# A change to a kernel

A Trainium2 kernel in raw Bass. Each change is traced through the code before it is run; then its result is given, and at the end why.

## The inputs

From the reference program:

~~~python
D_MODEL = 1024
BATCH = 1
SEQ = 512
DEPTH = 1
DEC_BATCH = 8
DEC_SEQ = 8
PAST_LEN = 2048
PAGE_SIZE = 128
A_GROUPS = ((128, 1), (512, 4), (2048, 16))
A_N_GROUPS = 3
A_HEADS = 8
A_HEAD_DIM = 64
A_WIDTH = A_HEADS * A_HEAD_DIM
A_STEPS = 128
A_BLOCK = 128
B_CHUNK = 128
B_GROUPS = 8
B_WIDTH = D_MODEL
B_GROUP_DIM = B_WIDTH // B_GROUPS
MOE_GROUPS = 4
MOE_EXPERTS_PER_GROUP = 4
MOE_EXPERTS = MOE_GROUPS * MOE_EXPERTS_PER_GROUP
MOE_TOP_K = 2
MOE_HIDDEN = 512
EPS = 1e-6
IN_COLS = 3 * A_N_GROUPS * A_WIDTH + 2 * B_WIDTH + 2 * D_MODEL
kernel_name = 'hybrid_dilated_attn_sgu_hmoe_step'
_drawn_inputs = setup_inputs
def setup_inputs(seed: int = 0) -> dict:
    key = jax.random.key(seed)
    ks = iter(jax.random.split(key, 40))
    def nrm(shape, scale):
        return jax.random.normal(next(ks), shape, jnp.float32) * scale
    L, D = DEPTH, D_MODEL
    x_prompt = nrm((BATCH, SEQ, D), 1.0)
    x_sample = nrm((DEC_BATCH, DEC_SEQ, D), 1.0)
    cache_kv_w128 = nrm((L, DEC_BATCH, min(A_GROUPS[0][0], PAST_LEN), 2, A_HEADS, A_HEAD_DIM), 1.0)
    cache_kv_w512 = nrm((L, DEC_BATCH, min(A_GROUPS[1][0], PAST_LEN), 2, A_HEADS, A_HEAD_DIM), 1.0)
    cache_kv_w2048 = nrm((L, DEC_BATCH, min(A_GROUPS[2][0], PAST_LEN), 2, A_HEADS, A_HEAD_DIM), 1.0)
    c_prompt = nrm((BATCH, D), 1.0)
    c_sample = nrm((DEC_BATCH, D), 1.0)
    return {
        'x_prompt': x_prompt,
        'x_sample': x_sample,
        'cache_kv_w128': cache_kv_w128,
        'cache_kv_w512': cache_kv_w512,
        'cache_kv_w2048': cache_kv_w2048,
        'c_prompt': c_prompt,
        'c_sample': c_sample,
        'w_ada': nrm((L, D, 6 * D), 0.5 * D ** -0.5),
        'b_ada': nrm((L, 6 * D), 0.02),
        'norm1_g': 1.0 + nrm((L, D), 0.05),
        'norm2_g': 1.0 + nrm((L, D), 0.05),
        'w_in': nrm((L, D, IN_COLS), D ** -0.5),
        'sgu_ln_g': 1.0 + nrm((L, B_WIDTH), 0.05),
        'sgu_ln_b': nrm((L, B_WIDTH), 0.02),
        'sgu_w': jnp.tril(nrm((L, B_GROUPS, B_CHUNK, B_CHUNK), B_CHUNK ** -0.5)),
        'sgu_b': 1.0 + nrm((L, B_GROUPS, B_CHUNK), 0.1),
        'w_pa': nrm((L, A_WIDTH, D), A_WIDTH ** -0.5),
        'w_pb': nrm((L, B_WIDTH, D), B_WIDTH ** -0.5),
        'w_o': nrm((L, D, D), D ** -0.5),
        'w_route_group': nrm((L, D, MOE_GROUPS), D ** -0.5),
        'b_route_group': nrm((L, MOE_GROUPS), 0.01),
        'w_route_expert': nrm((L, MOE_GROUPS, D, MOE_EXPERTS_PER_GROUP), D ** -0.5),
        'b_route_expert': nrm((L, MOE_GROUPS, MOE_EXPERTS_PER_GROUP), 0.01),
        'w_gate': nrm((L, MOE_EXPERTS, D, MOE_HIDDEN), D ** -0.5),
        'w_up': nrm((L, MOE_EXPERTS, D, MOE_HIDDEN), D ** -0.5),
        'w_down': nrm((L, MOE_EXPERTS, MOE_HIDDEN, D), MOE_HIDDEN ** -0.5),
        'normf_g': 1.0 + nrm((D,), 0.05),
        'w_ada_final': nrm((D, 2 * D), 0.5 * D ** -0.5),
        'b_ada_final': nrm((2 * D,), 0.02),
    }
def setup_inputs(seed=0):
    import zlib
    import numpy as np
    out = dict(_drawn_inputs(seed))
    spreads = {}
    factors = {'cache_kv_w128': 5.943,
     'cache_kv_w512': 2.905,
     'norm2_g': 3.394,
     'sgu_ln_b': 2.753,
     'sgu_b': 4.274,
     'b_route_group': 8.0,
     'b_route_expert': 8.0,
     'cache_kv_w2048': 4.329}
    for name, (base, spread) in spreads.items():
        noise = np.random.default_rng([zlib.crc32(name.encode()), seed]).standard_normal(out[name].shape)
        drawn = base * np.exp(spread * noise) if base else spread * noise
        out[name] = __import__('jax').numpy.asarray(drawn.astype(out[name].dtype))
    for name, factor in factors.items():
        out[name] = (out[name] * factor).astype(out[name].dtype)
    return out
~~~

## The kernel

This version passes the check below. Parts that the changes do not touch are left out, as marked.

~~~python
from contextlib import ExitStack
import numpy as np
import concourse.bass as bass
from concourse import mybir
F32 = mybir.dt.float32
F32R = mybir.dt.float32r
U32 = mybir.dt.uint32
ALU = mybir.AluOpType
ACT = mybir.ActivationFunctionType
AX = mybir.AxisListType
P = 128
D = 1024
KD = D // P
SEQ, NB, NT = 512, 8, 8
NS = NB * NT
TILES = 5
ROWS = [P] * 4 + [NS]
TOK = SEQ + NS
H, DH = 8, 64
AW = H * DH
# ... lines 21 to 23 left out
CH = 512
E_ALL, FF = 16, 512
# ... lines 26 to 29 left out
SLOTS = 4
SLOT = 4096
# ... lines 32 to 35 left out
KEYS = STEPS + NT
KT_SLOTS = 10
QUADS = ((0, 1), (1, 5), (5, 9), (9, 13))
WORK = 14936
OW = AW + 16
# ... lines 41 to 44 left out
    at = 0
# ... lines 46 to 57 left out
    def put(name, rows, a):
        c[:rows, CST[name][0]:CST[name][1]] = a
# ... lines 60 to 115 left out
def copy_keys(tp, KT, kTs, wait_keys_read):
    def copy(eng, unit, b, x):
        u, n = tp.first[f"kt{b}x{x}"], XT * b + x
        dst = KT[:, n % KT_SLOTS, :, :]
# ... lines 120 to 127 left out
        src = tp.bank(u).rearrange("p (k n) -> p k n", k=4)
# ... lines 129 to 133 left out
class Ring:
# ... lines 135 to 137 left out
        self.users, self.first = [], {}
        self.turn, self.at, self.before = list(range(len(banks))), [], []
    def stage(self, name, uses, user):
        self.first[name] = len(self.users)
        self.users += [user] * uses
        for _ in range(uses):
            b = self.turn.pop(0)
            self.turn.append(b)
            earlier = [m for m, used in enumerate(self.at) if used == b]
            self.before.append(earlier[-1] if earlier else None)
            self.at.append(b)
    def rotate(self, turn):
        self.turn = list(turn)
    def bank(self, m):
        return self.banks[self.at[m]]
    def wait_empty(self, pe, m):
        if self.before[m] is not None:
            self.wait_emptied(pe, self.before[m])
    def wait_emptied(self, eng, m):
        user = self.users[m]
        eng.wait_ge(self.emptied[user], self.users[:m + 1].count(user))
    def wait_filled(self, eng, m):
        eng.wait_ge(self.filled, m + 1)
    def done(self, m):
        return self.emptied[self.users[m]]
def build(nc, t, out):
    ctx = ExitStack()
    with ctx:
# ... lines 166 to 171 left out
        MIX0 = HT0 + 2 * KD * TOK
        WK0 = MIX0 + TILES * D
        KEPT0 = WK0 + WORK
        STAT0 = KEPT0 + 768 * 2 + 1536 + 2304
        base = -(-nc.sbuf_base // 32) * 32
        arena = ctx.enter_context(nc.sbuf_tensor("arena", [P, STAT0 + 672], F32))
        cst = ctx.enter_context(nc.sbuf_tensor("cst", [P, CONST_W], F32))
        kept, stat = arena[:, KEPT0:STAT0], arena[:, STAT0:STAT0 + 672]
        psum = ctx.enter_context(nc.psum_tensor("psum", [P, 8, CH], F32))
# ... lines 181 to 191 left out
        def at(start, *shape):
            return shaped(arena[:, start:start + int(np.prod(shape))], shape)
        laid = {}
        def part(start, *shape):
            n = int(np.prod(shape))
            if (start, n) not in laid:
                laid[start, n] = nc.alloc_sbuf_tensor_at(f"part_{start}_{n}", [P, n], F32R, offset=base + 4 * start)
            return shaped(laid[start, n][:, :], shape)
        def parts(start, lo_start, *shape):
            return part(start, *shape), part(lo_start, *shape)
        def slot(n):
            return at((n % SLOTS) * SLOT, SLOT)
        def half_slot(n):
            first = (n % SLOTS) * SLOT
            return at(first, 4, CH), *parts(first + HALF, first, 4, CH)
        hT, hT_lo = parts(HT0, HT0 + KD * TOK, KD, TOK)
        h4_raw = at(HT0, KD, TOK)[:, :, SEQ:TOK]
        h4, h4_lo = parts(KEPT0, KEPT0 + KD * NS, KD, NS)
        mix = at(MIX0, TILES, D)
        mixc = at(MIX0, KD, SEQ)
# ... lines 212 to 218 stand in the diff
        h_raw = shaped(nc.alloc_sbuf_tensor_at("h_raw", [P, KD * TOK], F32, offset=base + 4 * (HT0 + KD * TOK))[:, :], (KD, TOK))
        lng, lnb = at(WK0 + 5120, D), at(WK0 + 6144, D)
        x0 = at(WK0 + 7168, TILES, D)
        obT, obT_lo = parts(WK0, KEPT0, KD, TOK)
        ob4_raw = at(WK0, KD, TOK)[:, :, SEQ:TOK]
# ... lines 224 to 241 left out
        KT = at(MIX0, KT_SLOTS, 4, KEYS)
        om = at(MIX0 + 5440, AW)
        pT01, pT2, pTn = at(MIX0 + 5952, 2, P), at(MIX0 + 6208, 2, P), at(MIX0 + 6464, P)
        ssc = at(MIX0 + 6592, 2, 3, KEYS)
        sbias = at(MIX0 + 7408, 3, KEYS)
# ... lines 247 to 263 stand in the diff
        lgT, fold = kept[:, 1416:1416 + TILES * P], kept[:, 2568:2588]
        hot = [kept[:, a:a + TILES * P].rearrange("p (i n) -> p i n", i=TILES) for a in (0, 3072, 1200)]
        slot_hot = stat[:, 592:595].bitcast(U32)
        ssa, ssb, vara = stat[:, 176:181], stat[:, 181:186], stat[:, 186:191]
        brt = stat[:, 312:332]
# ... lines 269 to 290 left out
        earlier, nth = rt(780, TILES + 1, 16), rt(880, TILES, 16)
# ... lines 292 to 294 left out
        TAIL0 = MOE_SLOTS * SLOT
        xg = at(TAIL0, 2, D)
        yb = at(TAIL0 + 2 * D, 2, D)
        acT, acT_lo = parts(TAIL0 + 4 * D, TAIL0 + 4 * D + CH, 4, P)
# ... lines 299 to 311 stand in the diff
        bns = stat[:, 176:236].rearrange("p (i n) -> p i n", i=TILES)
        mv = stat[:, 240:250].rearrange("p (i n) -> p i n", i=TILES)
        nmin = stat[:, 176:208].rearrange("p (i h) -> p i h", i=4)
# ... lines 315 to 317 left out
        slot_in = [sem(f"slot_in{i}") for i in range(SLOTS)]
        mm_filled, mm_act, mm_dve = sem("mm_filled"), sem("mm_act"), sem("mm_dve")
        tp_filled, tp_act, tp_dve = sem("tp_filled"), sem("tp_act"), sem("tp_dve")
# ... lines 321 to 370 left out
        mm = Ring([psum[:, b, :] for b in range(5)], mm_filled, mm_act, mm_dve)
        ada_bank = psum[:, 5, :]
        tp = Ring([psum[:, b, :] for b in (6, 7, 5)], tp_filled, tp_act, tp_dve)
# ... lines 374 to 404 left out
        for b in range(NB + 2):
# ... lines 406 to 411 left out
            if b >= 2:
                tp.stage(f"ot{b - 2}", 1, "act")
            if b == NB:
                mm.stage("ga0", TILES, "act")
                tp.stage(f"pt{b - 1}", 1, "dve")
# ... lines 417 to 425 stand in the diff
        tp.stage("mix", 2, "dve")
        mm.stage("wo", 2 * TILES, "dve")
        Z_ORDER = [z for i in range(TILES + 2) for z in ([(i, 0)] if i < TILES else []) + ([(i - 2, 1)] if i >= 2 else [])]
        tp.stage("z", 2 * TILES, "act")
        mm.stage("lgT", TILES - 1, "act")
# ... lines 431 to 441 left out
        w_in, w_ada, w_adaf = t["w_in"][0], t["w_ada"][0], t["w_ada_final"]
        ADA_COLS = 4 * CH
        ada = [(w_ada, t["b_ada"][0], G) for G in range(3)] + [(w_adaf, t["b_ada_final"], 0)]
        QKV = 3 * 3 * AW
        stream, S0 = [], {}
        slot_last = []
        split = []
        def put(name, last, *srcs):
            S0.setdefault(name, []).extend(range(len(stream), len(stream) + len(srcs)))
            stream.extend(srcs)
            slot_last.extend(last)
            split.extend([False] * len(srcs))
        def put_chunks(name, last, w, js, between=None):
            for j, pair_ in zip(js, last):
                for m, h in zip(pair_, halves(w, j)):
                    put(name, [m], h)
                    split[-1] = True
                if between is not None:
                    put_ada(between, 2, 2)
        def paired(name, j):
            return name != "wo" and (name, j) not in (("v", 0), ("gb", 0))
        def columns_first(name):
            return name[0] == "q" or name in ("gb", "pb", "ga0", "ga1")
# ... lines 465 to 470 stand in the diff
        def quarters(m):
            return [(mm.bank(m)[64 * q:64 * q + NS, 256 * q:256 * q + 256], slice(256 * q, 256 * q + 256)) for q in range(2)]
        ada_at = [[] for _ in ada]
        def put_ada(G, count, together=1):
            w, _, col = ada[G]
# ... lines 476 to 496 left out
        for b in range(NB + 1):
            if b < NB:
                kv_slots(b, 0, [("kt", tp.first[f"kt{b}x{x - 1}"]) for x in (CLS0[2], XT)])
            if b == NB:
# ... lines 501 to 508 stand in the diff
        for n, src in enumerate(stream):
            totals[n % SLOTS] += 16 * (len(src) if isinstance(src, list) else 1)
# ... lines 511 to 517 stand in the diff
            if g == 0:
                return ap[:, i * P:(i + 1) * P]
            return ap[:, i:SEQ:4]
# ... lines 521 to 523 left out
        def rounds_of(eng):
            tp.wait_emptied(eng, tp.first["pos"])
            return eng.value_load(rounds_u[0:1, 0:1], min_val=1, max_val=EROWS // CAP)
        def prime(eng, count, *sems):
            for s in sems:
                eng.sem_inc(s, count)
        block = ctx.enter_context(nc.Block())
        def wait_slot_read(eng, n):
            last = slot_last[n]
            if isinstance(last, tuple):
                eng.wait_ge(ada_read if last[0] == "ada" else tp_filled, last[1] + 1)
            else:
                eng.wait_ge(mm_filled, last + 1)
        def wait_samples_read(eng, n):
            if n in lead_of:
                name, j, half = lead_of[n]
                if half == 0:
# ... lines 541 to 546 stand in the diff
            if quad == 3:
                eng.wait_ge(mm_filled, mm.first[f"ss{b}"] + 1)
            else:
                eng.wait_ge(kt_read, 3 * b + quad + 1)
        def store_rows(eng, G):
            eng.wait_ge(ada_out, G + 1)
            for j in range(4):
                r, at_ = 4 * (G - 1) + j, 32 * j
                cols = slice((r % 6) * CH, (r % 6 + 1) * CH)
                eng.dma_start(modp[r // 6:r // 6 + 1, cols], row_a[at_:at_ + 1, :]).then_inc(row_out, 16)
                eng.dma_start(mods[r // 6].rearrange("(b t) n -> b t n", t=NT)[:, :, cols],
                              row_a[at_ + 1:at_ + 9, :].unsqueeze(1).to_broadcast([NB, NT, CH])).then_inc(row_out, 16)
        def load_modulation(eng, norm):
            eng.wait_ge(row_out, 32 * (8, 12)[norm])
            for v, which in enumerate((2, 0, 1)):
                cols = slice(v * D, (v + 1) * D)
                eng.dma_start(mod[:, which, 0, :], modp[norm:norm + 1, cols].partition_broadcast(P)).then_inc(mod_in[norm], 16)
                eng.dma_start(mod[0:NS, which, 1, :], mods[norm, :, cols]).then_inc(mod_in[norm], 16)
        @block.sync
        def _(sp):
            sp.dma_start(x0[:, 0:4, :], t["x_prompt"][0].rearrange("(i p) d -> p i d", p=P)).then_inc(x_in, 16)
            sp.dma_start(x0[0:NS, 4, :], t["x_sample"].rearrange("b t d -> (b t) d")).then_inc(x_in, 16)
            for n, src in enumerate(stream):
                if n >= SLOTS:
                    wait_slot_read(sp, n - SLOTS)
                if split[n]:
                    sp.dma_start(half_slot(n)[0], src).then_inc(slot_in[n % SLOTS], 16)
                else:
                    for part_, a in src if isinstance(src, list) else [(slice(0, src.shape[1]), src)]:
                        dst = slot(n).rearrange("p (k n) -> p k n", n=a.shape[-1])[:, part_, :]
                        sp.dma_start(dst, a).then_inc(slot_in[n % SLOTS], 16)
# ... lines 578 to 580 left out
            def load(w, e, at_, h):
                src = w[bass.ds(e, 1)] if at_ < 4 else w[bass.ds(e, 1), :, h * CH:(h + 1) * CH]
                src = src.rearrange("a (k p) n -> p (a k) n", p=P)
# ... lines 584 to 590 stand in the diff
            for h in range(2):
                load(t["w_down"][0], 0, 4, h)
            sp.wait_ge(mm_filled, mm.first["lgT"] + TILES - 1)
# ... lines 594 to 617 left out
            for i in range(TILES):
                sp.wait_ge(y_done, i + 1)
                dst = out["y_prompt"][i * P:(i + 1) * P, :] if i < 4 else out["y_sample"]
# ... lines 621 to 623 left out
        def _(pool):
# ... lines 625 to 628 left out
            def load_biases(dst, G, signal):
                _, b, col = ada[G]
# ... lines 631 to 672 left out
            for g in range(3):
# ... lines 674 to 695 left out
                for i in range(4):
                    if g == 2 and i == 3:
                        pool.wait_ge(mm_filled, mm.first["s23"] + 2)
# ... lines 699 to 704 left out
            for g in range(3):
                pool.dma_start(oin[:, :, g * OW:(g + 1) * OW], oscr[g].rearrange("(i p) n -> p i n", p=P)).then_inc(oin_in, 16)
            pool.memset(Qm[:, 2048:4112], 0.0).then_inc(q_zero, 1)
            for b in range(NB):
                if b >= 2:
                    pool.wait_ge(mm_filled, mm.first[f"so{b - 2}"] + 1)
# ... lines 711 to 713 left out
            pool.wait_ge(mm_filled, mm.first[f"ss{NB - 1}"] + 1)
# ... lines 715 to 721 left out
            pool.dma_start(brt[:, 0:4], t["b_route_group"].partition_broadcast(P)).then_inc(rt_in, 16)
            pool.dma_start(brt[:, 4:20], t["b_route_expert"].rearrange("a g e -> a (g e)").partition_broadcast(P)).then_inc(rt_in, 16)
            pool.wait_ge(row_out, 32 * 8)
            pool.dma_start(shift9[0:1, :], modp[0:1, D:2 * D]).then_inc(shift_in, 16)
            pool.dma_start(shift9[1:9, :], mods[0].rearrange("(b t) n -> b t n", t=NT)[:, 0, D:2 * D]).then_inc(shift_in, 16)
            tp.wait_filled(pool, tp.first[f"ot{NB - 1}"])
# ... lines 728 to 734 stand in the diff
                pool.wait_ge(h2_done, i + 1)
                pool.dma_start(h2d[i * P:i * P + ROWS[i], :], hrow[0:ROWS[i], i, :]).then_inc(h2_out, 16)
            pool.wait_ge(gain_used, 1)
            pool.dma_start(gain, t["normf_g"].rearrange("(a n) -> a n", a=1).partition_broadcast(P)).then_inc(gain_in, 16)
            pool.wait_ge(h2_out, 16 * TILES)
            for e in range(3):
# ... lines 741 to 743 left out
                pool.indirect_dma_start(xg[:, e % 2, :], None, h2d, bass.IndirectOffsetOnAxis(
                    ap=slot_hot[:, e:e + 1], axis=0), bounds_check=TOK - 1, oob_is_err=False).then_inc(xg_in[e % 2], 16)
# ... lines 746 to 751 left out
            for par in range(2):
                pool.dma_start(yd[2 * TOK + par:2 * TOK + par + 1, :], h2d[par:par + 1, :]).then_inc(y_out[par], 16)
            pool.wait_ge(tok_out, 16 * 2 * TILES)
            pool.wait_ge(y_zeroed, 16 * (2 * TOK // P))
# ... lines 756 to 758 left out
            def fetch(pair_, par, turned, loads):
                row = ((pair_ % PAIRS) * 2 + par) * EROWS + (pair_ // PAIRS) * CAP
                pool.wait_ge(x_filled, turned)
# ... lines 762 to 797 left out
        def _(pe):
            used = [0]
            def slot_wait(n):
                pe.wait_ge(slot_in[n % SLOTS], slot_total[n])
# ... lines 802 to 808 left out
            def half_wait(n):
                pe.wait_ge(lo_done, halves_to[n])
            last_product = [None]
            def three_passes(out_, hi, lo, w_hi, w_lo, start, stop):
                nc.tensor.matmul(out_, hi, w_hi, start=start, stop=False)
                nc.tensor.matmul(out_, hi, w_lo, start=False, stop=False)
                last_product[0] = nc.tensor.matmul(out_, lo, w_hi, start=False, stop=stop)
            def tally(signal):
                last_product[0].then_inc(signal, 1)
# ... lines 818 to 827 left out
            def project(name, lhs, j, g=0, ahead=(None, None), at_=(1, 1), between=None):
                for half in range(2):
                    tiles = range(4) if paired(name, j) else range(TILES)
                    for i in tiles:
                        if i == at_[half] and ahead[half] is not None:
                            samples_product(*ahead[half], 1 - half)
                        half_product(name, lhs, j, g, half, i)
                        if between is not None:
                            between(half, i)
# ... lines 837 to 1044 left out
            def quad_scores(b, quad):
                m = mm.first[f"ss{b}"]
                x0_, x1_ = QUADS[quad]
                g, first, last = (0, 1, 2, 2)[quad], quad < 3, quad != 2
                cols = slice(g * KEYS, (g + 1) * KEYS)
# ... lines 1050 to 1073 left out
            def attend(b):
# ... lines 1075 to 1092 left out
                ins.then_inc(mm_filled, 1)
# ... lines 1094 to 1102 left out
            for b in range(NB + 2):
# ... lines 1104 to 1115 left out
                if b == NB:
                    for half in range(2):
                        samples_product("ga1", 0, h4_raw, half)
                if 2 <= b <= 5:
# ... lines 1120 to 1129 stand in the diff
                if c == 1:
                    u = tp.first["shift"] + 1
                    pe.wait_ge(rt_in, 16 * 7)
                    tp.wait_emptied(pe, u - 1)
                    tp.wait_empty(pe, u)
                    for k in range(KD):
# ... lines 1136 to 1153 stand in the diff
            nc.tensor.matmul(tp.bank(u)[:, 0:20], c_("selmod", 9)[:, 0:P], shift_lg9, start=True, stop=True)
            nc.tensor.matmul(tp.bank(u)[0:NS, 20:40], c_("selmod", 9)[:, P:P + NS], shift_lg9, start=True, stop=True
                             ).then_inc(tp_filled, 1)
            for i in range(TILES):
# ... lines 1158 to 1164 stand in the diff
                if i == 4:
                    tp.wait_emptied(pe, tp.first["mix"] + 1)
                half_product("wo", None, 0, 0, 0, i)
# ... lines 1168 to 1174 left out
            def routed(i):
                n, bank = ROWS[i], ada_bank
                tp.wait_emptied(pe, tp.first["z"] + Z_ORDER.index((i, 1)))
# ... lines 1178 to 1187 left out
                ins.then_inc(mm_filled if i else lgT_filled, 1)
# ... lines 1189 to 1225 left out
            nc.tensor.matmul(tp.bank(m)[:, 0:80], c_("before"), mask.rearrange("p i e -> p (i e)"), start=True, stop=False)
# ... lines 1227 to 1299 left out
            last = rounds * E_ALL
# ... lines 1301 to 1304 left out
            for i in range(TILES):
# ... lines 1306 to 1311 left out
                for c in range(2):
                    u, cols = psum[0:n, LAST_BANKS[i][c], :], slice(c * CH, (c + 1) * CH)
# ... lines 1314 to 1319 left out
        def _(act):
            steps = [0]
            def own(ins):
                steps[0] += 1
                ins.then_inc(act_step, 1)
                act.wait_ge(act_step, steps[0])
            def empty_samples(m, dst, func, scale=1.0):
                mm.wait_filled(act, m)
                for src, cols in quarters(m):
                    ins = nc.scalar.activation(dst[:, cols], src, func, scale=scale)
                ins.then_inc(mm.done(m), 1)
            def empty(ring, m, dst, n, func, scale=1.0, cols=CH, src=None):
                ring.wait_filled(act, m)
                nc.scalar.activation(dst, ring.bank(m)[0:n, 0:cols] if src is None else src, func,
                                     scale=scale).then_inc(ring.done(m), 1)
            parted = [0]
            def split_to(last):
                for n in range(parted[0], min(last + 1, N_SLOTS)):
                    if split[n]:
                        raw, hi, _ = half_slot(n)
                        act.wait_ge(slot_in[n % SLOTS], slot_total[n])
                        nc.scalar.activation(hi, raw, ACT.Copy).then_inc(hi_done, 1)
                    parted[0] = n + 1
            def turn_hi(first, u, n, dst):
                tp.wait_filled(act, first + u)
                nc.scalar.activation(dst, tp.bank(first + u)[:, 0:4 * n].rearrange("p (k n) -> p k n", k=4),
                                     ACT.Copy).then_inc(turned_hi, 1)
            def turn_in(first, u, n, dst):
                m = first + u
                empty(tp, m, dst, P, ACT.Copy, src=tp.bank(m)[:, 0:4 * n].rearrange("p (k n) -> p k n", k=4))
# ... lines 1350 to 1369 left out
            for k in range(KD):
                x = h_raw[:, k, 0:SEQ]
                own(nc.scalar.activation(x, x, ACT.Identity, scale=modT[:, 1, k, 0:1], bias=modT[:, 0, k, 0:1]))
                nc.scalar.activation(hT[:, k, 0:SEQ], x, ACT.Copy).then_inc(h_hi, 1)
# ... lines 1374 to 1376 left out
                    split_to(S0["v"][1])
            split_to(S0["v"][3])
            def empty_tiles(name, j, dst, func, cols, scale=1.0, turned=None):
# ... lines 1380 to 1386 stand in the diff
                        empty(mm, bank_of(name, j, i), dst[0:n, i, cols], n, func, scale)
            for j in range(2):
                split_to(S0["v"][3] + 2 * j)
                empty_tiles("v", j, mix, ACT.Gelu_apprx_tanh, slice(j * CH, (j + 1) * CH))
# ... lines 1391 to 1407 left out
            def copy_q(g):
                empty_samples(bank_of(f"q{g}", 0, 4), qn4[0:NS, :], ACT.Copy, scale=DH ** -0.5)
                for i in range(4):
# ... lines 1411 to 1413 left out
                    dst, src = qT[:, i, :], mm.bank(m)
                    if g:
                        dst, src = dst.rearrange("p (r n) -> p n r", r=4), src.rearrange("p (n r) -> p n r", r=4)
# ... lines 1417 to 1425 left out
            def turned(g, i, keys):
# ... lines 1427 to 1431 left out
            for g in range(3):
# ... lines 1433 to 1451 left out
                    exponentials(*tiles[i])
                if g < 2:
# ... lines 1454 to 1460 stand in the diff
                    split_to(S0["ga0"][1])
                    sigmoid_a(0)
                if b < NB:
                    for x in range(0, XT, 2):
                        key_copy(act, nc.scalar, b, x)
                    if b == 1:
                        act.wait_ge(lse_dif, 1)
                        nc.scalar.activation(fw, fw, ACT.Exp, scale=-1.0).then_inc(lse_exp, 1)
# ... lines 1469 to 1475 stand in the diff
                    act.wait_ge(s_max, b + 1)
                    for g in range(3):
# ... lines 1478 to 1480 left out
                    nc.scalar.activation(sf[:, b % 2, :], sf[:, b % 2, :], ACT.Exp, scale=-1.0).then_inc(s_exp, 1)
                if b == NB:
                    split_to(S0["ga1"][1])
# ... lines 1484 to 1495 stand in the diff
                turn_hi(tp.first["mix"], half, NS, mix4[0][:, 4 * half:4 * half + 4, :])
            split_to(S0["wo"][3])
# ... lines 1498 to 1517 left out
            def logits_out(i):
                dst = lgT[:, i * P:i * P + ROWS[i]]
                if i:
                    empty(mm, mm.first["lgT"] + i - 1, dst, P, ACT.Copy, cols=ROWS[i])
                else:
                    act.wait_ge(lgT_filled, 1)
                    nc.scalar.activation(dst, ada_bank[:, 0:P], ACT.Copy).then_inc(lgT_out, 1)
# ... lines 1525 to 1539 left out
            def high(at_, loads):
                raw, hi, _ = expert_half(at_)
# ... lines 1542 to 1553 left out
            def result(par, done, after, scale=1.0):
                act.wait_ge(y_out[par], after * 16)
                for c, (filled, out_) in enumerate(((y0_filled, y0_out), (y1_filled, y1_out))):
                    act.wait_ge(filled, done + 1)
                    nc.scalar.activation(yb[:, par, c * CH:(c + 1) * CH], psum[:, 5 + c, :], ACT.Copy,
                                         scale=scale).then_inc(out_, 1)
# ... lines 1560 to 1611 left out
        def _(dve):
            steps = [0]
            def own(ins):
                steps[0] += 1
                ins.then_inc(dve_step, 1)
                dve.wait_ge(dve_step, steps[0])
            V = nc.vector
            parted, turned_by_act = [0], [0]
            def split_to(last):
                for n in range(parted[0], min(last + 1, N_SLOTS)):
                    if split[n]:
                        raw, hi, lo = half_slot(n)
                        dve.wait_ge(hi_done, halves_to[n])
                        wait_samples_read(dve, n)
                        V.tensor_tensor(lo, raw, hi, ALU.subtract).then_inc(lo_done, 1)
                    parted[0] = n + 1
            def turn_lo(first, u, n, hi, lo, copies=1):
                turned_by_act[0] += copies
                dve.wait_ge(turned_hi, turned_by_act[0])
                V.tensor_tensor(lo, tp.bank(first + u)[:, 0:4 * n].rearrange("p (k n) -> p k n", k=4), hi,
                                ALU.subtract).then_inc(tp_dve, 1)
# ... lines 1633 to 1830 left out
            def spread_q(b):
                if b >= 2:
                    mm.wait_filled(dve, mm.first[f"ss{b - 2}"])
                for half in range(2):
                    r = slice(64 * half, 64 * half + 64)
                    for quad, g in enumerate((0, 1, 2, 2)):
                        a = b % 2 * 2048 + quad * 512 + half
                        dst = Qm[r, a:a + 520].rearrange("p (j x) -> p j x", x=130)[:, :, 0:P]
                        dst = dst.rearrange("p j (q v y) -> p j v q y", q=4, v=4)[:, :, 0:2, :, 0]
                        src = qTs[r, g, :, b * NT:(b + 1) * NT].rearrange("p j (v q) -> p j v q", v=2)
# ... lines 1841 to 1843 left out
            def place_exponentials(c):
# ... lines 1845 to 1854 left out
                ins.then_inc(tp_dve, 1)
            key_copy = copy_keys(tp, KT, kTs, wait_keys_read)
            own(V.memset(pT2, 0.0))
            tp.wait_emptied(dve, tp.first["qk2"] + TILES)
            own(V.memset(Qm[:, 0:2048], 0.0))
            spread_q(0)
# ... lines 1861 to 1866 stand in the diff
                            place_exponentials(b - 1)
                        key_copy(dve, V, b, x)
                        if 2 <= b <= 5 and x < 10:
# ... lines 1870 to 1875 left out
                    V.tensor_tensor(ssc[:, b % 2, :, :], mm.bank(m)[:, 0:3 * KEYS].rearrange("p (g n) -> p g n", g=3),
                                    sbias, ALU.add).then_inc(mm_dve, 1)
# ... lines 1878 to 1888 left out
                if b < NB:
# ... lines 1890 to 1900 left out
                    V.tensor_tensor(pnew.rearrange("p (g n) -> p g n", g=3), p[:, :, P:KEYS],
                                    f.unsqueeze(2).to_broadcast([P, 3, NT]), ALU.mult).then_inc(pn_ready, 1)
                if b >= 1:
# ... lines 1904 to 1906 left out
                    if c:
                        tp.wait_filled(dve, tp.first[f"ot{c - 1}"])
                    V.tensor_tensor(om, mm.bank(m), c_("dmask"), ALU.mult).then_inc(mm_dve, 1)
                if b == 0:
# ... lines 1911 to 1917 stand in the diff
            dve.wait_ge(mix_back, 32)
            def mix_low(c):
# ... lines 1920 to 1942 stand in the diff
                dve.wait_ge(mod_in[norm], 16 * 6)
                for s in range(2):
# ... lines 1945 to 1951 left out
            V.tensor_copy(shift_lg[0:NS, 4, :], tp.bank(u + 2)[0:NS, 20:40]).then_inc(tp_dve, 1)
# ... lines 1953 to 1964 left out
            def second_norm(i):
# ... lines 1966 to 1968 left out
                tp.wait_filled(dve, tp.first["z"] + Z_ORDER.index((i, 1)))
# ... lines 1970 to 2181 left out
~~~

## The check

Each version is built for the chip and then run in the instruction-level simulator with its race detector on. The run must end, and the outputs must be finite and agree with the reference within bounds. A version can fail by a data race, a semaphore race, a deadlock, NaN or inf, wrong values, a read of memory that it has not written, or a refusal by the build. The simulator fills memory that was never written with NaN and refuses most reads of bytes that still belong to an earlier tile.

## Change 1, to the kernel above

~~~diff
--- before.py
+++ after.py
@@ -212,7 +212,7 @@
         qTs = kept[:, 0:768].rearrange("p (g j n) -> p g j n", g=3, j=4)
         kTs = kept[:, 768:1536].rearrange("p (g j n) -> p g j n", g=3, j=4)
         vs = kept[:, 1536:3072].rearrange("p (g n) -> p g n", g=3)
-        oT = kept[:, 3072:5376].rearrange("p (j n) -> p j n", j=4)
+        oT4 = kept[:, 5120:5376].rearrange("p (j n) -> p j n", j=4)
         mod = at(WK0, 3, 2, D)
         gain_rows, gainT = at(WK0 + 4096, P)[0:KD, :], at(WK0 + 4096 + P, KD)
         modT = at(WK0 + 4096 + P + KD, 2, KD, 9)
@@ -247,17 +247,19 @@
         vnew = at(MIX0 + 7816, 2, AW)
         Qm = at(MIX0 + 8840, 2 * 2048 + 16)
         oin = at(MIX0 + 12960, 4, 3 * OW)
+        oin_parts = part(MIX0 + 12960, 4, 3 * OW)
+        oT, oT_lo = (oin_parts[:, :, OW + n * AW:OW + (n + 1) * AW] for n in range(2))
         pnew = at(MIX0 + 19296, 3 * NT)
         gain = at(WK0 + 6144, D)
-        sga = at(WK0 + 7168, TILES, D)
-        sgac = at(WK0 + 7168, KD, SEQ)
-        x1 = sga
+        x1 = at(WK0 + 7168, TILES, D)
+        sgac = at(KEPT0 + 3072, 4, SEQ), oin[:, :, 0:SEQ]
+        sga4 = at(MIX0 + 19504, CH), at(MIX0 + 12288, CH)
         mixP = [parts(HT0 + half * SLOT, HT0 + half * SLOT + HALF, 4, SEQ) for half in range(2)]
         mix4 = parts(HT0 + 2 * SLOT, HT0 + 2 * SLOT + KD * NS, KD, NS)
         gt_tmp = at(WK0 + 14336, CH)
         hrow = at(MIX0, TILES, D)
         junk = at(KEPT0 + 6 * CH, D)
-        zT, zT_s = at(3 * SLOT, KD, SEQ), at(KEPT0 + 2056, KD, NS)
+        zT, zT_s = at(0, KD, SEQ), at(KEPT0 + 2056, KD, NS)
         shift9, shiftT = kept[0:9, 0:D], kept[:, 1024:1096].rearrange("p (k n) -> p k n", k=KD)
         shift_lg9 = kept[0:9, 1100:1120]
         wrt = kept[:, 1160:1416].rearrange("p (k n) -> p k n", k=KD)
@@ -299,13 +301,15 @@
         sg, ac = at(TAIL0 + 5 * D, CH), at(TAIL0 + 5 * D + CH, CH)
         ahead = [at(WK0 + 12288, 4, CH), at(TAIL0 + 2 * D, 4, CH)]
         xgT, xgT_lo = parts(KEPT0, KEPT0 + 2 * D, 2, KD, P)
+        def expert_place(n):
+            return (n + 1) % SLOTS if n < SLOTS else n
         def expert_half(n):
-            first = n * SLOT
+            first = expert_place(n) * SLOT
             return at(first, 4, CH), *parts(first + HALF, first, 4, CH)
         LAST_BANKS = ((0, 1), (2, 3), (4, 7), (5, 6), (0, 1))
-        yg = at(0, TILES, 2, D)
-        spread = at(TILES * 2 * D, 3, TILES, P)
-        junk_end = at(3 * SLOT, D)
+        yg = at(SLOT, TILES, 2, D)
+        spread = at(SLOT + TILES * 2 * D, 3, TILES, P)
+        junk_end = at(0, D)
         zeros = at(KEPT0 + D, D)
         sgubT, sgubTs = stat[:, 640:648], stat[:, 648:656]
         ss, rs, lnr = stat[:, 152:157], stat[:, 160:165], stat[:, 168:173]
@@ -417,9 +421,17 @@
             if 1 <= b <= NB:
                 mm.stage(f"so{b - 1}", 1, "dve")
             if 2 <= b <= 5:
-                tp.stage(f"o{b - 2}", 1, "act")
-        mm.stage("ga1", TILES, "act")
-        mm.stage("pa", 2 * TILES, "dve")
+                tp.stage(f"o{b - 2}", 1, "dve")
+        GA1_ORDER = (4, 0, ("pa", 0), 1, 2, ("pa", 1), 3)
+        a, b, c, d, e = mm.turn
+        mm.stage("ga1", 2, "act")
+        mm.rotate((a, c, d, b, e))
+        mm.stage("pa_s0", 1, "dve")
+        mm.stage("ga1_12", 2, "act")
+        mm.stage("pa_s1", 1, "dve")
+        mm.stage("ga1_3", 1, "act")
+        mm.rotate((c, d, e, a, b))
+        mm.stage("pa", 8, "dve")
         tp.rotate((0, 1))
         THIRD_LAST = max(m for m, used in enumerate(tp.at) if used == 2)
         tp.stage("shift", 3, "dve")
@@ -465,6 +477,10 @@
         def tile_order(name, j):
             return (4, 0, 1, 2, 3) if paired(name, j) else (0, 1, 2, 3, 4)
         def bank_of(name, j, i):
+            if name == "ga1":
+                return mm.first["ga1"] + GA1_ORDER.index(i)
+            if name == "pa":
+                return mm.first["ga1"] + GA1_ORDER.index(("pa", j)) if i == 4 else mm.first["pa"] + 4 * j + i
             return mm.first[name] + TILES * j + tile_order(name, j).index(i)
         def projected(name, n=1):
             return [(bank_of(name, j, 0), mm.first[name] + TILES * j + TILES - 1) for j in range(n)]
@@ -501,8 +517,10 @@
                 put_chunks("ga0", projected("ga0"), w_in, [QKV // CH + 4])
             if b:
                 kv_slots(b - 1, 1, [mm.first[f"so{b - 1}"]] * 2)
-        put_chunks("ga1", projected("ga1"), w_in, [QKV // CH + 5])
-        put("pa", [mm.first["pa"] + 9], t["w_pa"][0].rearrange("(j p) n -> p j n", p=P))
+        put_chunks("ga1", [(bank_of("ga1", 0, 0), bank_of("ga1", 0, 3))], w_in, [QKV // CH + 5])
+        for c in range(2):
+            put("pa", [bank_of("pa", c, 3)], t["w_pa"][0].rearrange("(j p) n -> p j n", p=P)[:, :, c * CH:(c + 1) * CH])
+            split[-1] = True
         put_chunks("wo", projected("wo", 2), t["w_o"][0], range(2))
         N_SLOTS = len(stream)
         slot_total, totals = [], [0] * SLOTS
@@ -511,7 +529,7 @@
             slot_total.append(totals[n % SLOTS])
         halves_to = [sum(split[:n + 1]) for n in range(N_SLOTS)]
         LEADS = [(name, j, half) for name in sorted(S0, key=lambda a: S0[a][0]) for j in range(len(S0[name]) // 2)
-                 for half in range(2) if split[S0[name][2 * j]] and paired(name, j)]
+                 for half in range(2) if split[S0[name][2 * j]] and paired(name, j) and name != "pa"]
         lead_of = {S0[name][2 * j + half]: (name, j, half) for name, j, half in LEADS}
         leads_to = {unit: sum(half == 0 for _, _, half in LEADS[:n + 1]) for n, unit in enumerate(LEADS)}
         def perm(ap, g, i):
@@ -541,6 +559,8 @@
                     eng.wait_ge(samples_read, leads_to[name, j, half])
                 else:
                     mm.wait_filled(eng, bank_of(name, j, 4))
+            if n in S0["pa"]:
+                mm.wait_filled(eng, bank_of("pa", S0["pa"].index(n), 4))
         def wait_keys_read(eng, n):
             b, x = divmod(n, XT)
             quad = [x < x1_ for _, x1_ in QUADS].index(True)
@@ -584,7 +604,7 @@
                 src = src[:, 4 * h:4 * h + 4, :] if at_ < 4 else src
                 sp.dma_start(expert_half(at_ + h)[0], src).then_inc(half_in[at_ + h], 16)
             for at_ in range(3):
-                last = max(n for n in range(N_SLOTS) if n % SLOTS == at_)
+                last = max(n for n in range(N_SLOTS) if n % SLOTS == expert_place(at_))
                 wait_slot_read(sp, last)
                 load(t[("w_gate", "w_up")[at_ // 2]][0], 0, at_ - at_ % 2, at_ % 2)
             sp.wait_ge(mm_filled, mm.first["wo"] + 2 * TILES)
@@ -728,7 +748,7 @@
             pool.dma_start(mixc, mixd).then_inc(mix_back, 16)
             pool.dma_start(mix[0:NS, 4, :], mixd4).then_inc(mix_back, 16)
             load_modulation(pool, 0)
-            mm.wait_emptied(pool, mm.first["pa"] + 9)
+            mm.wait_emptied(pool, bank_of("pa", 1, 3))
             pool.dma_start(x1[:, 0:4, :], t["x_prompt"][0].rearrange("(i p) d -> p i d", p=P)).then_inc(x1_in, 16)
             pool.dma_start(x1[0:NS, 4, :], t["x_sample"].rearrange("b t d -> (b t) d")).then_inc(x1_in, 16)
             for i in range(TILES):
@@ -1120,10 +1140,21 @@
                     i = b - 2
                     pe.wait_ge(oc_done, i + 1)
                     transposes(tp.first[f"o{i}"], 0, P, [oin[:, i, k * P:(k + 1) * P] for k in range(4)])
-            project("ga1", H_PARTS, 0)
-            slot_wait(S0["pa"][0])
-            tp.wait_emptied(pe, tp.first[f"ot{NB - 1}"])
-            wpa = slot(S0["pa"][0]).rearrange("p (j n) -> p j n", j=4)
+            def branch_samples(half, i):
+                if half == 1 and i in (0, 2):
+                    c = i // 2
+                    m = bank_of("pa", c, 4)
+                    if c == 0:
+                        tp.wait_emptied(pe, tp.first[f"ot{NB - 1}"])
+                    mm.wait_empty(pe, m)
+                    slot_wait(S0["pa"][c])
+                    wpa = half_slot(S0["pa"][c])[0]
+                    for j in range(4):
+                        for out_, cols in quarters(m):
+                            ins = nc.tensor.matmul(out_, oT4[:, j, :], wpa[:, j, cols], start=(j == 0), stop=(j == 3))
+                    ins.then_inc(mm_filled, 1)
+            project("ga1", H_PARTS, 0, between=branch_samples)
+            tp.wait_emptied(pe, tp.first["o3"])
             pe.wait_ge(shift_in, 32)
             transposes(tp.first["shift"], 0, 9, [shift9[:, k * P:(k + 1) * P] for k in range(KD)])
             for c in range(2):
@@ -1136,18 +1167,15 @@
                         ins = nc.tensor.matmul(tp.bank(u)[0:9, 0:20], shiftT[:, k, :], wrt[:, k, 0:20],
                                                start=(k == 0), stop=(k == KD - 1))
                     ins.then_inc(tp_filled, 1)
-                for i in range(TILES):
-                    m = mm.first["pa"] + TILES * c + i
+                half_wait(S0["pa"][c])
+                _, wpa_hi, wpa_lo = half_slot(S0["pa"][c])
+                for i in range(4):
+                    m = bank_of("pa", c, i)
                     mm.wait_empty(pe, m)
                     for j in range(4):
-                        if i < 4:
-                            ins = nc.tensor.matmul(mm.bank(m), wpa[:, j, c * CH + i * P:c * CH + (i + 1) * P],
-                                                   oT[:, j, 0:SEQ], start=(j == 0), stop=(j == 3))
-                        else:
-                            for out_, cols in quarters(m):
-                                ins = nc.tensor.matmul(out_, oT[:, j, SEQ:TOK], wpa[:, j, c * CH:(c + 1) * CH][:, cols],
-                                                       start=(j == 0), stop=(j == 3))
-                    ins.then_inc(mm_filled, 1)
+                        w, o = slice(i * P, (i + 1) * P), slice(j * P, (j + 1) * P)
+                        three_passes(mm.bank(m), wpa_hi[:, j, w], wpa_lo[:, j, w], oT[:, :, o], oT_lo[:, :, o], j == 0, j == 3)
+                    tally(mm_filled)
             u = tp.first["shift"] + 2
             tp.wait_emptied(pe, u - 1)
             tp.wait_empty(pe, u)
@@ -1158,7 +1186,7 @@
                 if i == 0:
                     pe.wait_ge(mix_lo, 1)
                 if i == 1:
-                    mm.wait_emptied(pe, mm.first["pa"] + TILES + 4)
+                    mm.wait_emptied(pe, bank_of("pa", 1, 4))
                     for half in range(2):
                         transposes(tp.first["mix"], half, NS,
                                    [mix[0:NS, 4, (4 * half + k) * P:(4 * half + k + 1) * P] for k in range(4)])
@@ -1380,7 +1408,9 @@
                 for i in tile_order(name, j):
                     n = ROWS[i]
                     if i == 4 and paired(name, j):
-                        empty_samples(bank_of(name, j, 4), dst[0:NS, 4, cols], func, scale)
+                        empty_samples(bank_of(name, j, 4), dst[0:NS, 4, cols] if cols is not None else dst[0:NS, :], func, scale)
+                    elif cols is None:
+                        empty(mm, bank_of(name, j, i), turned[:, i, :], P, func, scale)
                     elif turned is not None and i < 4:
                         empty(mm, bank_of(name, j, i), turned[:, cols.start // P + i, :], P, func, scale)
                     else:
@@ -1454,7 +1484,7 @@
                     copy_q(g + 1)
                 turned(*tiles[3])
             def sigmoid_a(j):
-                empty_tiles(f"ga{j}", 0, sga, ACT.Sigmoid, slice(j * CH, (j + 1) * CH), turned=sgac)
+                empty_tiles(f"ga{j}", 0, sga4[j], ACT.Sigmoid, None, turned=sgac[j])
             tp.wait_emptied(act, tp.first["qk2"] + TILES)
             for b in range(NB + 2):
                 if b == NB:
@@ -1469,7 +1499,7 @@
                 if b >= 2:
                     u = tp.first[f"ot{b - 2}"]
                     tp.wait_filled(act, u)
-                    nc.scalar.activation(oT[:, :, SEQ + (b - 2) * NT:SEQ + (b - 1) * NT],
+                    nc.scalar.activation(oT4[:, :, (b - 2) * NT:(b - 1) * NT],
                                          tp.bank(u)[:, 0:4 * NT].rearrange("p (j n) -> p j n", j=4),
                                          ACT.Copy).then_inc(tp_act, 1)
                 if b < NB:
@@ -1484,12 +1514,12 @@
                 if b == 1:
                     act.wait_ge(row_out, 32 * 12)
                 if 2 <= b <= 5:
-                    turn_in(tp.first[f"o{b - 2}"], 0, P, oT[:, :, (b - 2) * P:(b - 1) * P])
-            split_to(S0["pa"][0])
+                    turn_hi(tp.first[f"o{b - 2}"], 0, P, oT[:, b - 2, :].rearrange("p (k n) -> p k n", k=4))
+            split_to(S0["pa"][1])
             sigmoid_a(1)
             split_to(S0["wo"][1])
             for c in range(2):
-                mm.wait_emptied(act, mm.first["pa"] + TILES * c + 3)
+                mm.wait_emptied(act, bank_of("pa", c, 3))
                 nc.scalar.activation(mixP[c][0], mixc[:, 4 * c:4 * c + 4, :], ACT.Copy).then_inc(mix_hi, 1)
             split_to(S0["wo"][2])
             for half in range(2):
@@ -1861,6 +1891,8 @@
             for b in range(NB + 1):
                 if b == NB:
                     split_to(S0["ga0"][1])
+                if 3 <= b <= 6:
+                    turn_lo(tp.first[f"o{b - 3}"], 0, P, *(x[:, b - 3, :].rearrange("p (k n) -> p k n", k=4) for x in (oT, oT_lo)))
                 if b < NB:
                     for x in range(1, XT, 2):
                         if b and x == PT_AT:
@@ -1911,7 +1943,7 @@
                     group_differences()
                 if b == 1:
                     group_weights()
-            split_to(S0["wo"][1])
+            split_to(S0["pa"][1])
             u = tp.first["shift"]
             tp.wait_filled(dve, u)
             V.tensor_copy(shiftT, tp.bank(u)[:, 0:9 * KD].rearrange("p (k n) -> p k n", k=KD)).then_inc(tp_dve, 1)
@@ -1920,23 +1952,28 @@
                 hi, lo = mixP[c]
                 dve.wait_ge(mix_hi, c + 1)
                 V.tensor_tensor(lo, mixc[:, 4 * c:4 * c + 4, :], hi, ALU.subtract).then_inc(mix_lo, 1)
+            def mixed(c, i):
+                n = ROWS[i]
+                m = bank_of("pa", c, i)
+                s_, x = (sgac[c][:, i, :], mixc[:, 4 * c + i, :]) if i < 4 else (
+                    sga4[c][0:n, :], mix[0:n, i, c * CH:(c + 1) * CH])
+                mm.wait_filled(dve, m)
+                mm.wait_emptied(dve, bank_of(f"ga{c}", 0, i))
+                for src, cols in quarters(m) if i == 4 else [(mm.bank(m), slice(0, CH))]:
+                    ins = V.tensor_tensor(s_[:, cols], src, s_[:, cols], ALU.mult)
+                own(ins)
+                V.tensor_tensor(x, x, s_, ALU.add).then_inc(mm_dve, 1)
             for c in range(2):
-                if c == 1:
-                    tp.wait_filled(dve, u + 1)
-                    V.tensor_tensor(shift_lg9, tp.bank(u + 1)[0:9, 0:20], brt[0:9, :], ALU.add).then_inc(tp_dve, 1)
-                for i in range(TILES):
-                    n = ROWS[i]
-                    m = mm.first["pa"] + TILES * c + i
-                    s_, x = (sgac[:, 4 * c + i, :], mixc[:, 4 * c + i, :]) if i < 4 else (
-                        sga[0:n, i, c * CH:(c + 1) * CH], mix[0:n, i, c * CH:(c + 1) * CH])
-                    mm.wait_filled(dve, m)
-                    mm.wait_emptied(dve, bank_of(f"ga{c}", 0, i))
-                    for src, cols in quarters(m) if i == 4 else [(mm.bank(m), slice(0, CH))]:
-                        ins = V.tensor_tensor(s_[:, cols], src, s_[:, cols], ALU.mult)
-                    own(ins)
-                    V.tensor_tensor(x, x, s_, ALU.add).then_inc(mm_dve, 1)
-                    if c == 1 and i == 0:
-                        mix_low(0)
+                mixed(c, 4)
+            split_to(S0["wo"][1])
+            for i in range(4):
+                mixed(0, i)
+            tp.wait_filled(dve, u + 1)
+            V.tensor_tensor(shift_lg9, tp.bank(u + 1)[0:9, 0:20], brt[0:9, :], ALU.add).then_inc(tp_dve, 1)
+            for i in range(4):
+                mixed(1, i)
+                if i == 0:
+                    mix_low(0)
             mix_low(1)
             def scale_gain(norm):
                 dve.wait_ge(gain_in, 16 * (norm + 2))
~~~

### Trace

1. Hunks in order.
   - `oT4` takes kept[5120:5376]. `oT` and `oT_lo` become F32R views of `oin` columns 528:1040 and 1040:1552.
   - `sgac` splits into KEPT0+3072 and `oin` columns 0:512. `sga4` sits at MIX0+19504 and MIX0+12288. `x1` keeps its address. `zT` moves to slot 0.
   - Expert halves 0..3 move to slots 1,2,3,0; `yg`, `spread` and `junk_end` rotate likewise.
   - Ring stages: `o` user becomes dve; `ga1` and `pa` interleave with bank rotations; `bank_of` follows.
   - `pa` becomes two split half-slots. LEADS excludes it, and `wait_samples_read` covers it.
   - SP and Pool waits are renamed.
   - PE: `branch_samples`, wait on `o3`, three-pass `pa`, earlier wait before `mix` transposes.
   - ACT: `cols is None`, `turn_hi` for o, `split_to` to pa[1].
   - DVE: `turn_lo` at b=3..6, `mixed`, reordered splits.

2. Bank order. Let `mm.turn` be (a,b,c,d,e). `mm.stage("ga1", 2)` gives tile 4 bank a and tile 0 bank b. After `rotate((a, c, d, b, e))`, pa_s0 gets a, ga1 tiles 1,2 get c,d, pa_s1 gets b and tile 3 gets e. After the second rotate, pa has c,d,e,a,b,c,d,e. Offsets from `first["ga1"]` are 4→0, 0→1, pa0→2, 1→3, 2→4, pa1→5, 3→6, and pa starts at 7.

3. Does PE raise `mm_filled` in that order? The ga1 sample product is issued in both halves at b == NB. Half 0 then holds tiles 0..3 open in b,c,d,e. Half 1 finishes tile 0, then pa_s0, tiles 1 and 2, pa_s1, tile 3. `half == 1 and i in (0, 2)` produces exactly this. The TensorE page of the Trainium skill says matmuls complete in program order, so the counts agree.

4. Is a bank overwritten while open? pa_s0 waits for ga1 tile 4, emptied by ACT; pa_s1 waits for tile 0. pa(0,0..3) wait for tiles 1,2,3 and pa_s0; pa(1,0) waits for pa_s1; pa(1,1) waits for pa(0,0). ACT empties ga1 as 4,0,1,2,3. DVE empties (0,4),(1,4),(0,0..3),(1,0..3). Both match the stage order that `wait_emptied` counts.

5. `quarters` puts its two outputs at partitions 0 and 64. They share a bank with interleaved `start`, but the Trainium skill's PSUM page confines the clear to the written quadrants. Both groups survive.

6. Half-slot life: `raw` and `lo` share `first`; `hi` is at first+HALF. PE reads raw as `wpa`. ACT reads raw, then signals `hi_done`. DVE waits for `hi_done` and for the filled pa(c,4) before writing lo, so both readers are finished. PE's full pass waits through `half_wait`. The slot is released at pa(c,3), its last reader.

7. Is there a cycle? DVE `split_to(S0["pa"][1])` first makes the ga1 lows, then waits for pa_s0 and pa_s1. PE needs the ga1 lows, `ot7`, ga1 tile 4 and tile 0 emptied. ACT does `split_to(S0["pa"][1])` before `sigmoid_a(1)`, but that needs only the loads. The loads wait on slots four earlier: pa0 and pa1 follow the two kv slots and ga1, so they wait on so7-era slots. There is no cycle. wo0 and wo1 wait for the ga1 slots, wo2 and wo3 for pa0 and pa1. DVE splits only to wo[1] before `mixed(0, i)`, and ACT reaches wo[1] without waiting for DVE on pa's tiles.

8. The o ring. At b=2 PE transposes o0 after `oc_done` 1, and ACT writes oT row 0 and raises `turned_hi`. At b=3 DVE starts with `turn_lo` for o0, before any key copy of b=3. This matches o0 being staged last in b=2. The last is o3: hi at b=5, lo at b=6. ACT's b=2 step needs nothing from DVE b=3, so PE's later bank waits finish. `turned_by_act` grows by one each time, before the mix turns.

9. Does oT overwrite live `oin`? Row i spans 1584 floats. Transposes read columns 0:512, after combination of row i; hi goes to 528:1040, lo to 1040:1552. Those old group columns are consumed before `oc_done`. `group_weights` runs at b == 1, before the first write. `sgac[1]` overwrites columns 0:512 only after ga1 is filled, later on PE than o3's transposes.

10. Other addresses. Qm is MIX0+8840..12952; `sga4[1]` is 12288..12800, written once ga1's samples are filled, which follows ss7 on PE. `sgac[0]` ends at KEPT0+5120, where `oT4` begins; `oT4` ends at the kept width 5376. `obT_lo` ends at 4608 and is read before. `sga4[0]` is 19504..20016, below 20056. `oin` ends at 19296 and `pnew` at 19320. Other holders of this strip are in left-out lines. `gt_tmp` (19456..19968) overlaps it; its use is left out.

11. Product layout: `oT[:, :, o]` is [P,4,128], row i giving tokens 128i..128i+127 of feature block j. That equals the old oT[:, j, 0:SEQ] order. `wpa_hi[:, j, w]` holds column c*512+i*128. The output bank is [P,512] against a 4×128 moving pattern: 512 elements, one bank. Whether the builder demands equal ranks is not shown.

12. `x1` loading waits for pa(1,3), now the last DVE pa use. The increment rides the add that reads `s_`, and the earlier counts cover `sga4[1]` and `sgac[1]`. PE's reads of oT are complete then too.

13. Does the earlier `wait_emptied(pe, bank_of("pa", 1, 4))` expose something? The transposes read only mix[0:NS, 4, :], written by `mixed(0,4)` and `mixed(1,4)`. The count for (1,4) includes (0,4). Prompt columns go through `mix_lo`. It closes.

14. Slot rotation: the stream grows by one slot, so the last user of old slot k sits in k+1 mod 4. `expert_place(at_)` selects exactly those, and zT moves from slot 3 to 0. `yg` covers 4096..14336, `spread` ends at 16256 < 16384, and `junk_end` is 0..1024. The role of each old slot rotates intact. Left-out expert lines reach memory through `expert_half` where visible.

15. `empty_tiles` with `cols=None` writes `sga4[j][0:NS, :]` and `sgac[j][:, i, :]`, both 512 wide, before `mixed` waits on ga emptied. `a, b, c, d, e` rebind after the b loop, and the loops shown rebind their own.

16. Forecast: no visible line fails. The riskiest new access is the in-place lo of pa over the raw weights read by the sample product. It is closed by `mm.wait_filled(eng, bank_of("pa", S0["pa"].index(n), 4))`. The residual doubt is the unseen strip under `sga4[0]` and the 3-D moving operand.

Verdict before the run: it passes the check (chance of passing: 80 in 100).

### Result

The version passed the check. It also gave the right result on a Trainium2 chip.

## Why change 1 passed

A near version failed with a data race:

~~~text
PsumBankConflict: PSUM bank conflict (core 0): Activation READ(psum) and the earlier PE WRITE(psum) both use PSUM bank 0, partitions 0-31, and nothing orders them: the earlier instruction is PE instruction #3846 and engine Activation is only synchronized with PE instructions through #3844.
Prior Instruction I-5591 :  PE Matmult out=[dt.float32@psum_set:[[4096, 128], [1, 512]]] in=[dt.float32r@part_20992_4608_50_set+2304:[[4608, 128], [1, 512]], dt.float32r@part_6144_2048_89_set+128:[[2048, 128], [1, 128]]] start_tensor_calc=False stop_tensor_calc=False tile_size=(128, 128) tile_position=(0, 0) 
[cut]
~~~

From that version to this one:

~~~diff
--- before.py
+++ after.py
@@ -423,6 +423,14 @@
             if 2 <= b <= 5:
                 tp.stage(f"o{b - 2}", 1, "dve")
-        mm.stage("ga1", TILES, "act")
-        mm.stage("pa", 2 * TILES, "dve")
+        GA1_ORDER = (4, 0, ("pa", 0), 1, 2, ("pa", 1), 3)
+        a, b, c, d, e = mm.turn
+        mm.stage("ga1", 2, "act")
+        mm.rotate((a, c, d, b, e))
+        mm.stage("pa_s0", 1, "dve")
+        mm.stage("ga1_12", 2, "act")
+        mm.stage("pa_s1", 1, "dve")
+        mm.stage("ga1_3", 1, "act")
+        mm.rotate((c, d, e, a, b))
+        mm.stage("pa", 8, "dve")
         tp.rotate((0, 1))
         THIRD_LAST = max(m for m, used in enumerate(tp.at) if used == 2)
@@ -470,6 +478,8 @@
             return (4, 0, 1, 2, 3) if paired(name, j) else (0, 1, 2, 3, 4)
         def bank_of(name, j, i):
+            if name == "ga1":
+                return mm.first["ga1"] + GA1_ORDER.index(i)
             if name == "pa":
-                return mm.first[name] + (j if i == 4 else 2 + 4 * j + i)
+                return mm.first["ga1"] + GA1_ORDER.index(("pa", j)) if i == 4 else mm.first["pa"] + 4 * j + i
             return mm.first[name] + TILES * j + tile_order(name, j).index(i)
         def projected(name, n=1):
@@ -508,5 +518,5 @@
             if b:
                 kv_slots(b - 1, 1, [mm.first[f"so{b - 1}"]] * 2)
-        put_chunks("ga1", projected("ga1"), w_in, [QKV // CH + 5])
+        put_chunks("ga1", [(bank_of("ga1", 0, 0), bank_of("ga1", 0, 3))], w_in, [QKV // CH + 5])
         for c in range(2):
             put("pa", [bank_of("pa", c, 3)], t["w_pa"][0].rearrange("(j p) n -> p j n", p=P)[:, :, c * CH:(c + 1) * CH])
@@ -739,5 +749,5 @@
             pool.dma_start(mix[0:NS, 4, :], mixd4).then_inc(mix_back, 16)
             load_modulation(pool, 0)
-            mm.wait_emptied(pool, mm.first["pa"] + 9)
+            mm.wait_emptied(pool, bank_of("pa", 1, 3))
             pool.dma_start(x1[:, 0:4, :], t["x_prompt"][0].rearrange("(i p) d -> p i d", p=P)).then_inc(x1_in, 16)
             pool.dma_start(x1[0:NS, 4, :], t["x_sample"].rearrange("b t d -> (b t) d")).then_inc(x1_in, 16)
~~~

The easiest place to break is the count on `mm_filled`. `wait_filled` asks only for `m + 1`, so stage indices must follow PE's completion order, by the code's rule. `branch_samples` runs in half 1 after tiles 0 and 2, so PE signals ga1 4, ga1 0, pa_s0, ga1 1, ga1 2, pa_s1, ga1 3. `GA1_ORDER = (4, 0, ("pa", 0), 1, 2, ("pa", 1), 3)` and the split stages give those increments offsets 0 to 6.

The near version staged five ga1 uses in a row and put pa's sample uses after them. Tile 1 then had offset 2 and ACT waited for three increments beyond the start, but the third came from pa_s0. The message fits. PE's write has `start_tensor_calc=False stop_tensor_calc=False`. Its moving operand is `part_20992_4608` at +2304, the low part of h at k = 4, the first k of half 1. Its weights start at +128, the columns of tile 1. ACT is synchronized only through #3844, and #3846 comes later. That the ACT read is `sigmoid_a(1)` emptying tile 1, released by pa_s0, is likely, since the message does not name it. The rotations also keep tile 3's bank e, open since half 0, away from pa_s1, which takes b.

The trace in hindsight. The forecast was right. Step 3 decided it: it matched PE's issue order to the staged indices, and step 2's offsets 0 to 6 with pa at 7 recount correctly, as do the bank reuses of step 4. Step 16 ranked the in-place low half of pa first, while the near run broke on the count. Step 9's claim that the old group columns are consumed before `oc_done`, and step 10's account of the strip under `sga4[0]`, rested on left-out lines. The pass settles for this version that the strip, including `gt_tmp`, causes no fault, and that the builder accepts the 4 by 128 moving operand of step 11.

To carry over. When work that raises a shared counting semaphore is interleaved into an existing sequence, list the increments in issue order and check that every waiter's index follows that list.
